# A change to a kernel

A Trainium2 kernel in Tile for eight cores. Each change is traced through the code before it is run; then its result is given, and at the end why.

## The reference

~~~python
import jax, jax.numpy as jnp
from jax import lax
import numpy as np
D_MODEL = 1024
BATCH = 1
SEQ = 1024
DEPTH = 1
CHUNK = 64
LEFT_CHUNKS = 8
BAND = (LEFT_CHUNKS + 1) * CHUNK
ATT_HEADS = 8
ATT_HEAD_DIM = 64
ATT_WIDTH = ATT_HEADS * ATT_HEAD_DIM
MAX_REL = 128
LRU_WIDTH = D_MODEL
LRU_BLOCKS = 16
LRU_BLOCK = LRU_WIDTH // LRU_BLOCKS
CONV_WIDTH = 4
LRU_C = 8.0
D_FF = 2816
N_SUB = 3
EPS = 1e-6
PROJ_SIZES = (ATT_WIDTH, ATT_WIDTH, ATT_WIDTH, LRU_WIDTH, LRU_WIDTH, D_MODEL, D_MODEL)
PROJ_WIDTH = sum(PROJ_SIZES)
kernel_name = "hybrid_chunked_attn_rglru_macaron_block"
def rmsnorm(x, g):
    xf = x.astype(jnp.float32)
    y = xf * lax.rsqrt(jnp.mean(xf * xf, axis=-1, keepdims=True) + EPS)
    return (y * g.astype(jnp.float32)).astype(x.dtype)
def modulate(h, shift, scale):
    return h * (1 + scale[:, None, :]) + shift[:, None, :]
def swiglu(h, w_gu, w_down):
    g, u = jnp.split(h @ w_gu, 2, axis=-1)
    return (jax.nn.silu(g) * u) @ w_down
def chunked_attention(q, k, v, rel_bias):
    b, s, _ = q.shape
    nc = s // CHUNK
    q = q.reshape(b, nc, CHUNK, ATT_HEADS, ATT_HEAD_DIM)
    k = k.reshape(b, nc, CHUNK, ATT_HEADS, ATT_HEAD_DIM)
    v = v.reshape(b, nc, CHUNK, ATT_HEADS, ATT_HEAD_DIM)
    pad = ((0, 0), (LEFT_CHUNKS, 0), (0, 0), (0, 0), (0, 0))
    kp, vp = jnp.pad(k, pad), jnp.pad(v, pad)
    kb = jnp.concatenate([kp[:, j:j + nc] for j in range(LEFT_CHUNKS + 1)], axis=2)
    vb = jnp.concatenate([vp[:, j:j + nc] for j in range(LEFT_CHUNKS + 1)], axis=2)
    scores = jnp.einsum('bnqhd,bnkhd->bhnqk', q, kb).astype(jnp.float32) * (ATT_HEAD_DIM ** -0.5)
    qi = jnp.arange(CHUNK)[:, None]
    kj = jnp.arange(BAND)[None, :]
    rel = jnp.clip(qi - kj + LEFT_CHUNKS * CHUNK, -MAX_REL, MAX_REL) + MAX_REL
    bias = rel_bias.astype(jnp.float32)[:, rel]
    scores = scores + bias[None, :, None, :, :]
    valid = (jnp.arange(nc)[:, None] - LEFT_CHUNKS + jnp.arange(BAND)[None, :] // CHUNK) >= 0
    scores = jnp.where(valid[None, None, :, None, :], scores, jnp.finfo(jnp.float32).min)
    p = jax.nn.softmax(scores, axis=-1).astype(v.dtype)
    out = jnp.einsum('bhnqk,bnkhd->bnqhd', p, vb)
    return out.reshape(b, s, ATT_WIDTH)
def causal_depthwise_conv(x, w, bias):
    rhs = w[:, None, :]
    y = lax.conv_general_dilated(x, rhs, window_strides=(1,), padding=[(CONV_WIDTH - 1, 0)],
                                 dimension_numbers=('NWC', 'WIO', 'NWC'),
                                 feature_group_count=x.shape[-1])
    return y + bias
def block_diag_linear(x, w, bias):
    b, s, _ = x.shape
    xb = x.reshape(b, s, LRU_BLOCKS, LRU_BLOCK)
    return jnp.einsum('bsnk,nkj->bsnj', xb, w).reshape(b, s, LRU_WIDTH) + bias
def rg_lru(x, w_a, b_a, w_x, b_x, lam):
    r = jax.nn.sigmoid(block_diag_linear(x, w_a, b_a).astype(jnp.float32))
    i = jax.nn.sigmoid(block_diag_linear(x, w_x, b_x).astype(jnp.float32))
    log_a = -LRU_C * r * jax.nn.softplus(-lam.astype(jnp.float32))
    a = jnp.exp(log_a)
    mult = jnp.sqrt(-jnp.expm1(2.0 * log_a))
    u = mult * (i * x.astype(jnp.float32))
    def combine(left, right):
        a1, b1 = left
        a2, b2 = right
        return a1 * a2, a2 * b1 + b2
    _, h = lax.associative_scan(combine, (a, u), axis=1)
    return h.astype(x.dtype)
def mixer(h, w_in, rel_bias, conv_w, conv_b, lru_wa, lru_ba, lru_wx, lru_bx, lru_lambda,
          w_att_o, w_rec_o, w_out):
    proj = h @ w_in
    idx = [int(v) for v in np.cumsum(PROJ_SIZES)[:-1]]
    q, k, v, xr, yr, g_att, g_rec = jnp.split(proj, idx, axis=-1)
    att = chunked_attention(q, k, v, rel_bias) @ w_att_o
    xr = causal_depthwise_conv(xr, conv_w, conv_b)
    rec = (rg_lru(xr, lru_wa, lru_ba, lru_wx, lru_bx, lru_lambda) * jax.nn.gelu(yr)) @ w_rec_o
    merged = jax.nn.sigmoid(g_att) * att + jax.nn.sigmoid(g_rec) * rec
    return merged @ w_out
def sandwich(x, fn, g_pre, g_post, shift, scale, gate, res_w):
    h = modulate(rmsnorm(x, g_pre), shift, scale)
    y = rmsnorm(fn(h), g_post)
    return x + res_w * gate[:, None, :] * y
def setup_float32(seed: int = 0) -> dict:
    key = jax.random.key(0)
    ks = jax.random.split(key, 24)
    L, D, F, W = DEPTH, D_MODEL, D_FF, LRU_WIDTH
    nrm = lambda k, shape, fan_in: jax.random.normal(k, shape, jnp.float32) * (fan_in ** -0.5)
    u = jax.random.uniform(ks[20], (L, W), jnp.float32, 0.9, 0.999)
    p = u ** (1.0 / LRU_C)
    lam = jnp.log(p) - jnp.log1p(-p)
    return {
        "x": jax.random.normal(ks[0], (BATCH, SEQ, D), jnp.float32),
        "c": jax.random.normal(ks[1], (BATCH, D), jnp.float32),
        "w_ada": nrm(ks[2], (L, D, N_SUB * 3 * D), D) * 0.5,
        "b_ada": 0.02 * jax.random.normal(ks[3], (L, N_SUB * 3 * D), jnp.float32),
        "norm_pre": 1.0 + 0.05 * jax.random.normal(ks[4], (L, N_SUB, D), jnp.float32),
        "norm_post": 1.0 + 0.05 * jax.random.normal(ks[5], (L, N_SUB, D), jnp.float32),
        "ffn1_w_gu": nrm(ks[6], (L, D, 2 * F), D),
        "ffn1_w_down": nrm(ks[7], (L, F, D), F),
        "w_in": nrm(ks[8], (L, D, PROJ_WIDTH), D),
        "rel_bias": 0.5 * jax.random.normal(ks[9], (L, ATT_HEADS, 2 * MAX_REL + 1), jnp.float32),
        "conv_w": nrm(ks[10], (L, CONV_WIDTH, W), CONV_WIDTH),
        "conv_b": 0.02 * jax.random.normal(ks[11], (L, W), jnp.float32),
        "lru_wa": nrm(ks[12], (L, LRU_BLOCKS, LRU_BLOCK, LRU_BLOCK), LRU_BLOCK),
        "lru_ba": 0.02 * jax.random.normal(ks[13], (L, W), jnp.float32),
        "lru_wx": nrm(ks[14], (L, LRU_BLOCKS, LRU_BLOCK, LRU_BLOCK), LRU_BLOCK),
        "lru_bx": 0.02 * jax.random.normal(ks[15], (L, W), jnp.float32),
        "lru_lambda": lam,
        "w_att_o": nrm(ks[16], (L, ATT_WIDTH, D), ATT_WIDTH),
        "w_rec_o": nrm(ks[17], (L, W, D), W),
        "w_out": nrm(ks[18], (L, D, D), D),
        "ffn2_w_gu": nrm(ks[19], (L, D, 2 * F), D),
        "ffn2_w_down": nrm(ks[21], (L, F, D), F),
    }
def reference_float32(x, c, w_ada, b_ada, norm_pre, norm_post, ffn1_w_gu, ffn1_w_down, w_in, rel_bias,
              conv_w, conv_b, lru_wa, lru_ba, lru_wx, lru_bx, lru_lambda, w_att_o, w_rec_o,
              w_out, ffn2_w_gu, ffn2_w_down):
    b = x.shape[0]
    c_act = jax.nn.silu(c)
    for l in range(DEPTH):
        mod = (c_act @ w_ada[l] + b_ada[l]).reshape(b, N_SUB, 3, D_MODEL)
        ffn1 = lambda h: swiglu(h, ffn1_w_gu[l], ffn1_w_down[l])
        mix = lambda h: mixer(h, w_in[l], rel_bias[l], conv_w[l], conv_b[l], lru_wa[l], lru_ba[l],
                              lru_wx[l], lru_bx[l], lru_lambda[l], w_att_o[l], w_rec_o[l], w_out[l])
        ffn2 = lambda h: swiglu(h, ffn2_w_gu[l], ffn2_w_down[l])
        x = sandwich(x, ffn1, norm_pre[l, 0], norm_post[l, 0], mod[:, 0, 0], mod[:, 0, 1], mod[:, 0, 2], 0.5)
        x = sandwich(x, mix, norm_pre[l, 1], norm_post[l, 1], mod[:, 1, 0], mod[:, 1, 1], mod[:, 1, 2], 1.0)
        x = sandwich(x, ffn2, norm_pre[l, 2], norm_post[l, 2], mod[:, 2, 0], mod[:, 2, 1], mod[:, 2, 2], 0.5)
    return x
_drawn_inputs = setup_float32
def setup_float32(seed=0):
    import zlib
    import numpy as np
    out = dict(_drawn_inputs(seed))
    spreads = {}
    factors = {'norm_post': 3.156, 'rel_bias': 3.193, 'conv_b': 3.043, 'lru_ba': 26.935, 'lru_bx': 8.0}
    for name, (base, spread) in spreads.items():
        noise = np.random.default_rng([zlib.crc32(name.encode()), seed]).standard_normal(out[name].shape)
        drawn = base * np.exp(spread * noise) if base else spread * noise
        out[name] = __import__('jax').numpy.asarray(drawn.astype(out[name].dtype))
    for name, factor in factors.items():
        out[name] = (out[name] * factor).astype(out[name].dtype)
    return out
def setup_inputs():
    return {k: jnp.asarray(v).astype(jnp.bfloat16) for k, v in setup_float32(0).items()}
def reference(**inputs):
    out = reference_float32(**{k: v.astype(jnp.float32) for k, v in inputs.items()})
    return jax.tree.map(lambda v: v.astype(jnp.bfloat16), out)
~~~

## The kernel

This version passes the check below.

~~~python
import concourse.bass as bass
from concourse import mybir
BF = mybir.dt.bfloat16
F32 = mybir.dt.float32
ACTF = mybir.ActivationFunctionType
ALU = mybir.AluOpType
AX = mybir.AxisListType
EIGHT = ("core_a", "core_b", "hbm")
D = 1024
DFF = 2816
FL = DFF // 8
EPS = 1e-6
NEG = -1.0e30
def input_shard_spec():
    return {
        "x": (None, EIGHT, None),
        "c": (None, EIGHT),
        "w_ada": (None, EIGHT, None),
        "rel_bias": (None, EIGHT, None),
        "conv_w": (None, None, EIGHT),
        "conv_b": (None, EIGHT),
        "lru_wa": (None, EIGHT, None, None),
        "lru_ba": (None, EIGHT),
        "lru_wx": (None, EIGHT, None, None),
        "lru_bx": (None, EIGHT),
        "lru_lambda": (None, EIGHT),
    }
def kernel(tc, ins, outs):
    nc = tc.nc
    out = outs[0]
    GROUP = [list(range(8))]
    pid = nc.sync.partition_id()
    from contextlib import ExitStack
    with ExitStack() as es:
        P = lambda name, bufs=1, **k: es.enter_context(tc.sbuf_pool(name=name, bufs=bufs, **k))
        dst = P("dst")
        cst = P("cst")
        wts = P("wts")
        reg = P("reg")
        work = P("work", 2)
        psum = es.enter_context(tc.psum_pool(name="mm", bufs=4))
        psum2 = es.enter_context(tc.psum_pool(name="mm2", bufs=2))
        es.enter_context(tc.manual_schedule(engines={mybir.EngineType.PE}))
        hta = dst.tile([128, 8, 8, 128], BF, name="hta")
        htb = dst.tile([128, 8, 8, 128], BF, name="htb")
        ract = dst.tile([128, 22, 128], BF, name="ract")
        rrec = dst.tile([128, 8, 128], BF, name="rrec")
        rg = dst.tile([128, 8, 256], BF, name="rg")
        ratt = dst.tile([128, 4, 128], BF, name="ratt")
        rmod0 = dst.tile([128, 8, 16], F32, name="rmod0")
        rmod1 = dst.tile([128, 8, 56], F32, name="rmod1")
        def after(dma, *insts):
            for i in insts:
                tc.add_manual_dep(dma.ins, i.ins.name, mybir.DependencyInfo(mybir.DependencyClass.Sync, mybir.DependencyReason.DATA),
                                  reason="load behind the exchange")
        def behind(inst, prev):
            tc.add_manual_dep(inst.ins, prev.ins.name, mybir.DependencyInfo(mybir.DependencyClass.NoSync, mybir.DependencyReason.DATA),
                              reason="issue order")
            return inst
        xb0 = cst.tile([128, 1024], BF, name="xb0")
        nc.sync.dma_start(out=xb0[:], in_=ins["x"][0])
        ccol = cst.tile([128, 1], BF, name="ccol")
        nc.scalar.dma_start(out=ccol[:], in_=ins["c"][0].rearrange("(p o) -> p o", o=1))
        rb = cst.tile([1, 257], BF, name="rb")
        rflip = cst.tile([128, 2], BF, name="rflip")
        ada = wts.tile([128, 9216], BF, name="ada", tag="A")
        nc.sync.dma_start(out=ada[:, 0:2048], in_=ins["w_ada"][0][:, 0:2048])
        vrow = cst.tile([128, 128], BF, name="vrow")
        nc.scalar.dma_start(out=vrow[0:72, :], in_=ins["b_ada"][0].rearrange("(j p) -> j p", p=128))
        nc.scalar.dma_start(out=vrow[72:96, :], in_=ins["norm_pre"][0].rearrange("s (j p) -> (s j) p", p=128))
        def load_gu(name):
            g = wts.tile([128, 8, FL], BF, name=name + "g", tag="wg")
            u = wts.tile([128, 8, FL], BF, name=name + "u", tag="wu")
            src = ins[name][0]
            d = nc.sync.dma_start(out=g[:], in_=src[:, bass.ds(pid * FL, FL)].rearrange("(k p) f -> p k f", p=128))
            second = lambda: nc.sync.dma_start(out=u[:], in_=src[:, bass.ds(pid * FL + DFF, FL)].rearrange("(k p) f -> p k f", p=128))
            return g, u, d, second
        def load_down(name, *behind):
            t = reg.tile([128, 22, 1024], BF, name=name, offset=0)
            src = ins[name][0].rearrange("(R t q) d -> t R q d", t=22, q=16)
            for a in range(22):
                after(nc.sync.dma_start(out=t[:, a, :], in_=src[a]), *behind)
            return t
        wg1, wu1, _, load_u1 = load_gu("ffn1_w_gu")
        nc.scalar.dma_start(out=vrow[96:120, :], in_=ins["norm_post"][0].rearrange("s (j p) -> (s j) p", p=128))
        vrow2 = cst.tile([8, 128], BF, name="vrow2")
        wina = wts.tile([128, 8, 384], BF, name="wina")
        winb = wts.tile([128, 8, 320], BF, name="winb")
        win = ins["w_in"][0]
        def load_win(dst_ap, base, n):
            d = nc.sync.dma_start(out=dst_ap, in_=win[:, bass.ds(pid * n + base, n)].rearrange("(k p) f -> p k f", p=128))
            after(d, lastac)
        def load_mixer():
            load_win(wina[:, :, 128:256], 1536, 128)
            load_win(wina[:, :, 0:64], 0, 64)
            load_win(wina[:, :, 64:128], 512, 64)
            load_win(wina[:, :, 256:384], 2560, 128)
            load_win(winb[:, :, 0:64], 1024, 64)
            load_win(winb[:, :, 64:192], 3584, 128)
            load_win(winb[:, :, 192:320], 4608, 128)
        ident = cst.tile([128, 128], BF, name="ident")
        anti = cst.tile([128, 128], BF, name="anti")
        halfi = cst.tile([128, 128], BF, name="halfi")
        ones = cst.tile([128, 128], BF, name="ones")
        nhalf = cst.tile([128, 1], F32, name="nhalf")
        warm = cst.tile([128, 1], F32, name="warm")
        nc.vector.memset(nhalf[:], -0.5)
        nc.scalar.activation(out=warm[:], in_=nhalf[:], func=ACTF.Silu)
        nc.vector.memset(ident[:], 0.0)
        nc.vector.memset(ones[:], 1.0)
        nc.vector.memset(anti[:], 0.0)
        nc.vector.memset(halfi[:], 0.0)
        for t, v, pat, base in ((ident, 1.0, -1, 0), (anti, 1.0, 1, -127), (halfi, 0.5, -1, 0)):
            nc.gpsimd.affine_select(out=t[:], in_=t[:], compare_op=ALU.not_equal, fill=v, base=base,
                                    pattern=[[pat, 128]], channel_multiplier=1)
        bh = cst.tile([128, 640], BF, name="bh")
        wab = cst.tile([128, 128], BF, name="wab")
        wxb = cst.tile([128, 128], BF, name="wxb")
        def load_small():
            nc.sync.dma_start(out=rflip[:], in_=ins["rel_bias"][0, 0, 0:256].rearrange("(a p) -> p a", p=128))
            nc.sync.dma_start(out=rb[:], in_=ins["rel_bias"][0])
            nc.sync.dma_start(out=vrow2[0:4, :], in_=ins["conv_w"][0])
            for i, n in enumerate(["conv_b", "lru_ba", "lru_bx", "lru_lambda"]):
                nc.sync.dma_start(out=vrow2[4 + i:5 + i, :], in_=ins[n][:, :])
            nc.gpsimd.memset(wab[:], 0.0)
            nc.gpsimd.memset(wxb[:], 0.0)
            for b in range(2):
                s = slice(64 * b, 64 * b + 64)
                nc.sync.dma_start(out=wab[s, s], in_=ins["lru_wa"][0, b])
                nc.sync.dma_start(out=wxb[s, s], in_=ins["lru_wx"][0, b])
        def position_bias():
            rrow = cst.tile([1, 768], BF, name="rrow")
            nc.vector.tensor_copy(out=rrow[:, 0:512], in_=rb[:, 256:257].to_broadcast([1, 512]))
            pfl = psum.tile([1, 256], F32, name="pfl", tag="mm")
            nc.tensor.matmul(pfl[:, 0:128], lhsT=rflip[:, 1:2], rhs=anti[:], start=True, stop=True)
            nc.tensor.matmul(pfl[:, 128:256], lhsT=rflip[:, 0:1], rhs=anti[:], start=True, stop=True)
            nc.vector.tensor_copy(out=rrow[:, 512:768], in_=pfl[:])
            rdram = nc.dram_tensor("rdram", [768], BF)
            nc.sync.dma_start(out=rdram[:].rearrange("(o n) -> o n", o=1), in_=rrow[:])
            hankel = bass.AP(tensor=rdram, offset=0, ap=[[1, 128], [1, 640]])
            nc.sync.dma_start(out=bh[:], in_=hankel)
        es.enter_context(tc.collective(
            replica_groups=GROUP,
            shared_outs=[hta[:], htb[:], ract[:], rrec[:], rg[:], ratt[:], rmod0[:], rmod1[:]],
            sems=25,
        ))
        cc = tc._current_collective
        semi = iter(cc.sems)
        def send(dst_ap, src_ap, acq, **kw):
            s = next(semi)
            inc = cc.remote_dma_broadcast_einops(dst_ap, src_ap, remote_sem=s, **kw)
            cc.wait_inc(s, inc, acquire=[acq])
        def rsqrt(ms):
            r = work.tile([128, 1], F32, name="rstd")
            nc.gpsimd.tensor_tensor(out=r[:], in0=ms, in1=nhalf[:], op=ALU.pow)
            return r
        PIECES = (0, 1, 2, 3)
        def keep_warm(n):
            pw = psum2.tile([128, 512], F32, name="pw", tag="ps")
            for i in range(n):
                nc.tensor.matmul(pw[:], lhsT=ident[:], rhs=xb0[:, 0:512], start=True, stop=True)
        def transposes(srcs, scl, shf, hsrc, ht):
            last = []
            for n, j in enumerate(PIECES):
                pt = psum.tile([128, 2, 128], F32, name="ptn", tag="mm")
                for k in range(2):
                    kk = 2 * j + k
                    for i, (xs, dg) in enumerate(srcs):
                        nc.tensor.matmul(pt[:, k, :], lhsT=xs[:, kk * 128:(kk + 1) * 128], rhs=dg[:], start=(i == 0), stop=(i == len(srcs) - 1))
                if scl is None:
                    eng = nc.scalar.copy if n % 2 else nc.vector.tensor_copy
                    last.append(eng(out=hsrc[:, 2 * j:2 * j + 2, :], in_=pt[:]))
                else:
                    for k in range(2):
                        kk = 2 * j + k
                        o = hsrc[:, kk, :]
                        sc, sf = scl[:, kk:kk + 1], shf[:, kk:kk + 1]
                        if n % 2:
                            last.append(nc.scalar.activation(out=o, in_=pt[:, k, :], func=ACTF.Identity, scale=sc, bias=sf))
                        else:
                            last.append(nc.vector.tensor_scalar(out=o, in0=pt[:, k, :], scalar1=sc, scalar2=sf, op0=ALU.mult, op1=ALU.add))
                dv = ht[:, :, 2 * j:2 * j + 2, :]
                send(dv.rearrange("p r k t -> p r (k t)"), hsrc[:, 2 * j:2 * j + 2, :].rearrange("p k t -> p (k t)"), dv,
                     repeat="R p f -> S p R f")
            return last
        cact = cst.tile([128, 1], BF, name="cact")
        nc.scalar.activation(out=cact[:], in_=ccol[:], func=ACTF.Silu)
        hs0 = work.tile([128, 8, 128], BF, name="hs", tag="hs", bufs=1)
        junk = work.tile([128, 1024], BF, name="junk", tag="junk", bufs=1)
        ss0 = cst.tile([128, 1], F32, name="ss0")
        nc.scalar.activation(out=junk[:], in_=xb0[:], func=ACTF.Square, accum_out=ss0[:])
        sxx = cst.tile([128, 1], F32, name="sxx0")
        nc.vector.tensor_scalar(out=sxx[:], in0=ss0[:], scalar1=1.0 / D, scalar2=EPS, op0=ALU.mult, op1=ALU.add)
        r0 = rsqrt(sxx[:])
        dg0 = work.tile([128, 128], BF, name="dgn")
        nc.vector.tensor_scalar_mul(out=dg0[:], in0=ident[:], scalar1=r0[:])
        def ada_piece(j0, j1, rm):
            n = j1 - j0
            pm = psum.tile([128, n], F32, name="pm", tag="mm")
            for j in range(n):
                nc.tensor.matmul(pm[:, j:j + 1], lhsT=ada[:, (j0 + j) * 128:(j0 + j + 1) * 128], rhs=cact[:], start=True, stop=True)
            sm = cst.tile([128, n], F32, name=f"sm{j0}")
            cp = nc.vector.tensor_copy(out=sm[:], in_=pm[:])
            send(rm[:], sm[:], rm[:], repeat="R p f -> S p R f")
            return cp
        smc = ada_piece(0, 16, rmod0)
        last0 = transposes([(xb0, dg0)], None, None, hs0, hta)
        after(load_u1(), *last0)
        mod = cst.tile([128, 72], F32, name="mod")
        scl0 = cst.tile([128, 8], F32, name="scl0")
        arrived = []
        def bulk1():
            d = nc.sync.dma_start(out=ada[:, 2048:9216], in_=ins["w_ada"][0][:, 2048:9216])
            after(d, *arrived)
            load_small()
            return load_down("ffn1_w_down", *arrived)
        wreco = wts.tile([128, 8, 1024], BF, name="wreco")
        watto = wts.tile([128, 4, 1024], BF, name="watto")
        pvec = psum.tile([128, 128], F32, name="pvec", tag="mm")
        nc.tensor.matmul(pvec[:, 0:120], lhsT=vrow[0:120, :], rhs=ident[0:120, 0:120], start=True, stop=True)
        vec = cst.tile([128, 128], F32, name="vec")
        nc.vector.tensor_copy(out=vec[:, 0:120], in_=pvec[:, 0:120])
        def mod_finish(j0, j1, rm):
            nc.vector.tensor_reduce(out=mod[:, j0:j1], in_=rm[:].rearrange("p r j -> p j r"), axis=AX.X, op=ALU.add)
            nc.vector.tensor_add(out=mod[:, j0:j1], in0=mod[:, j0:j1], in1=vec[:, j0:j1])
        scl = [scl0] + [cst.tile([128, 8], F32, name=f"scl{s}") for s in (1, 2)]
        gcol = [cst.tile([128, 8], F32, name=f"gcol{s}") for s in range(3)]
        grow = [cst.tile([128, 1024], BF, name=f"grow{s}") for s in range(3)]
        shf = [mod[:, 24 * s:24 * s + 8] for s in range(3)]
        def mk_scl(s):
            nc.vector.scalar_tensor_tensor(out=scl[s][:], in0=mod[:, 24 * s + 8:24 * s + 16], scalar=1.0,
                                           in1=vec[:, 72 + 8 * s:80 + 8 * s], op0=ALU.add, op1=ALU.mult)
        def mk_gate(s):
            nc.vector.scalar_tensor_tensor(out=gcol[s][:], in0=mod[:, 24 * s + 16:24 * s + 24], scalar=(0.5, 1.0, 0.5)[s],
                                           in1=vec[:, 96 + 8 * s:104 + 8 * s], op0=ALU.mult, op1=ALU.mult)
            dgg = work.tile([128, 8, 128], BF, name="dgg", tag="junk", bufs=1)
            nc.vector.tensor_tensor(out=dgg[:], in0=ident[:].unsqueeze(1).to_broadcast([128, 8, 128]),
                                    in1=gcol[s][:].unsqueeze(2).to_broadcast([128, 8, 128]), op=ALU.mult)
            pb = psum2.tile([128, 1024], F32, name="pb", tag="ps")
            for h in range(2):
                nc.tensor.matmul(pb[:, h * 512:(h + 1) * 512], lhsT=ones[:], rhs=dgg[:, 4 * h:4 * h + 4, :], start=True, stop=True)
            nc.scalar.copy(out=grow[s][:], in_=pb[:])
        mod_finish(0, 16, rmod0)
        mk_scl(0)
        for k in range(8):
                v = hta[:, :, k, :]
                i = nc.vector.tensor_scalar(out=v, in0=v, scalar1=scl[0][:, k:k + 1], scalar2=shf[0][:, k:k + 1], op0=ALU.mult, op1=ALU.add)
                if k == 0:
                    arrived.append(i)
        wd1 = bulk1()
        dcw = cst.tile([128, 4, 128], BF, name="dcw")
        hba = cst.tile([128, 2], F32, name="hba")
        sp = cst.tile([128, 1], F32, name="sp")
        ch = cst.tile([128, 1], F32, name="ch")
        nch = cst.tile([128, 1], F32, name="nch")
        def lru_vectors():
            pvec = psum.tile([128, 128], F32, name="pvec", tag="mm")
            nc.tensor.matmul(pvec[:, 0:8], lhsT=vrow2[:], rhs=ident[0:8, 0:8], start=True, stop=True)
            nc.vector.tensor_copy(out=vec[:, 120:128], in_=pvec[:, 0:8])
            for j in range(4):
                nc.vector.tensor_scalar_mul(out=dcw[:, j, :], in0=ident[:], scalar1=vec[:, 120 + j:121 + j])
            nc.vector.tensor_scalar_mul(out=hba[:], in0=vec[:, 125:127], scalar1=0.5)
            nc.scalar.activation(out=sp[:], in_=vec[:, 127:128], func=ACTF.Softplus, scale=-1.0)
            nc.vector.tensor_scalar_mul(out=ch[:], in0=sp[:], scalar1=-4.0)
            nc.vector.tensor_scalar_mul(out=nch[:], in0=sp[:], scalar1=2.0)
        TS = ((0, 8), (8, 16), (16, 22))
        def ffn_up(ht, wg, wu, hook=None, g_first=False):
            for i, (t0, t1) in enumerate(TS):
                if i == 2 and hook is not None:
                    hook()
                m = (t1 - t0) * 16
                cs = slice(t0 * 16, t1 * 16)
                pg = [psum.tile([128, 512], F32, name="pg", tag="mm") for _ in range(2)]
                pu = psum2.tile([128, 2, 512], F32, name="pu", tag="ps")
                gm = lambda k: [nc.tensor.matmul(pg[h][0:m, :], lhsT=wg[:, k, cs], rhs=ht[:, 4 * h:4 * h + 4, k, :], start=(k == 0), stop=(k == 7)) for h in range(2)]
                um = lambda k: [nc.tensor.matmul(pu[0:m, h, :], lhsT=wu[:, k, cs], rhs=ht[:, 4 * h:4 * h + 4, k, :], start=(k == 0), stop=(k == 7)) for h in range(2)]
                if i == 0 and g_first:
                    for f in (gm, um):
                        for k in range(8):
                            f(k)
                else:
                    for k in range(8):
                        gm(k)
                        um(k)
                ac = work.tile([128, 1024], BF, name="ac")
                for h in range(2):
                    sg = work.tile([128, 512], BF, name="sg")
                    nc.scalar.activation(out=sg[0:m, :], in_=pg[h][0:m, :], func=ACTF.Silu)
                    la = nc.vector.tensor_tensor(out=ac[0:m, h * 512:(h + 1) * 512], in0=pu[0:m, h, :], in1=sg[0:m, :], op=ALU.mult)
                dv = ract[:, t0:t1, :]
                send(dv, ac[0:m].rearrange("p (s f) -> p s f", s=8), dv, rearrange="R (t q) S f -> S (R q) t f", sizes=dict(q=16))
            return la
        def ffn_down(wd, hook=None):
            py = [psum.tile([128, 512], F32, name="py", tag="mm") for _ in range(2)]
            for i, (t0, t1, h) in enumerate(((0, 8, 0), (8, 16, 0), (0, 16, 1), (16, 22, 0), (16, 22, 1))):
                for t in range(t0, t1):
                    nc.tensor.matmul(py[h][:], lhsT=ract[:, t, :], rhs=wd[:, t, h * 512:(h + 1) * 512], start=(t == 0), stop=(t == 21))
                if hook is not None:
                    hook(i)
            return py
        def norm_chain(py, s, x_f, x_b, sxx, xname, final=False):
            ssy = work.tile([128, 2], F32, name="ssy", bufs=1)
            syy = work.tile([128, 2], F32, name="syy", bufs=1)
            sxy = work.tile([128, 2], F32, name="sxy", bufs=1)
            yg = work.tile([128, 1024], BF, name="yg", bufs=1)
            sy0 = work.tile([128, 1], F32, name="sy0", bufs=1)
            hcs = [slice(h * 512, (h + 1) * 512) for h in range(2)]
            def sq_y(h):
                junk = work.tile([128, 512], BF, name="junka", tag="junka")
                nc.scalar.activation(out=junk[:], in_=py[h][:], func=ACTF.Square, accum_out=ssy[:, h:h + 1])
            def gated(h):
                return nc.vector.tensor_tensor(out=yg[:, hcs[h]], in0=py[h][:], in1=grow[s][:, hcs[h]], op=ALU.mult)
            def cross(h):
                junk = work.tile([128, 512], BF, name="junkv", tag="junkv")
                nc.vector.scalar_tensor_tensor(out=junk[:], in0=yg[:, hcs[h]], scalar=2.0 / D, in1=x_b[:, hcs[h]],
                                               op0=ALU.mult, op1=ALU.mult, accum_out=sxy[:, h:h + 1])
            def sq_yg(h):
                junk = work.tile([128, 512], BF, name="junka", tag="junka")
                nc.scalar.activation(out=junk[:], in_=yg[:, hcs[h]], func=ACTF.Square, accum_out=syy[:, h:h + 1])
            sq_y(0)
            gated(0)
            nc.vector.tensor_scalar_add(out=sy0[:], in0=ssy[:, 0:1], scalar1=D * EPS)
            sq_y(1)
            gated(1)
            if not final:
                for h in range(2):
                    cross(h)
                    sq_yg(h)
            ms = work.tile([128, 1], F32, name="ms")
            nc.vector.tensor_scalar(out=ms[:], in0=ssy[:, 1:2], scalar1=sy0[:], scalar2=1.0 / D, op0=ALU.add, op1=ALU.mult)
            r = rsqrt(ms[:])
            if final:
                x3 = work.tile([128, 1024], BF, name=xname, tag="junk", bufs=1)
                for h in range(2):
                    hc = slice(h * 512, (h + 1) * 512)
                    nc.vector.scalar_tensor_tensor(out=x3[:, hc], in0=yg[:, hc], scalar=r[:], in1=x_f[:, hc], op0=ALU.mult, op1=ALU.add)
                return x3
            s2 = work.tile([128, 2], F32, name="s2", bufs=1)
            nc.vector.tensor_scalar(out=s2[:, 0:1], in0=syy[:, 0:1], scalar1=syy[:, 1:2], scalar2=1.0 / D, op0=ALU.add, op1=ALU.mult)
            nc.vector.tensor_add(out=s2[:, 1:2], in0=sxy[:, 0:1], in1=sxy[:, 1:2])
            t1 = work.tile([128, 1], F32, name="t1", bufs=1)
            nc.vector.tensor_scalar(out=t1[:], in0=s2[:, 0:1], scalar1=r[:], scalar2=s2[:, 1:2], op0=ALU.mult, op1=ALU.add)
            sxn = cst.tile([128, 1], F32, name="sx" + xname)
            nc.vector.tensor_scalar(out=sxn[:], in0=t1[:], scalar1=r[:], scalar2=sxx[:], op0=ALU.mult, op1=ALU.add)
            r2 = rsqrt(sxn[:])
            dga = work.tile([128, 128], BF, name="dgna")
            dgb = work.tile([128, 128], BF, name="dgnb")
            nc.vector.tensor_scalar(out=dga[:], in0=ident[:], scalar1=r[:], scalar2=r2[:], op0=ALU.mult, op1=ALU.mult)
            nc.vector.tensor_scalar_mul(out=dgb[:], in0=ident[:], scalar1=r2[:])
            return yg, r, [(yg, dga), (x_b, dgb)], sxn
        def mod_rest():
            ada_piece(16, 72, rmod1)
            lru_vectors()
            position_bias()
        def gates(i):
            if i in (1, 2):
                mk_gate(i - 1)
        lastac = ffn_up(hta, wg1, wu1, mod_rest, g_first=True)
        load_mixer()
        after(nc.sync.dma_start(out=watto[:], in_=ins["w_att_o"][0].rearrange("(p t) d -> p t d", t=4)), lastac)
        mod_finish(16, 72, rmod1)
        mk_scl(1)
        mk_scl(2)
        py1 = ffn_down(wd1, gates)
        wout = wts.tile([128, 8, 1024], BF, name="wout", tag="A")
        yg1, rr1, srcs, sxx1 = norm_chain(py1, 0, xb0, xb0, sxx, "x1")
        keep_warm(14)
        hs1 = work.tile([128, 8, 128], BF, name="hs", tag="hs", bufs=1)
        last1 = transposes(srcs, scl[1], shf[1], hs1, htb)
        x1 = cst.tile([128, 1024], F32, name="x1")
        after(nc.scalar.activation(out=warm[:], in_=nhalf[:], func=ACTF.Gelu_apprx_tanh), *last1)
        i = nc.vector.scalar_tensor_tensor(out=x1[:], in0=yg1[:], scalar=rr1[:], in1=xb0[:], op0=ALU.mult, op1=ALU.add)
        after(i, *last1)
        x1b = work.tile([128, 1024], BF, name="xbf", bufs=1)
        nc.vector.tensor_copy(out=x1b[:], in_=x1[:])
        wg2, wu2, d, load_u2 = load_gu("ffn2_w_gu")
        d = (d, load_u2())
        d = (nc.sync.dma_start(out=wreco[:], in_=ins["w_rec_o"][0].rearrange("(k p) d -> p k d", p=128)),) + d + (
            nc.sync.dma_start(out=wout[:], in_=ins["w_out"][0].rearrange("(k p) d -> p k d", p=128)),)
        for i in d:
            after(i, *last1)
        for r, c in ((slice(64, 128), slice(576, 640)), (slice(0, 64), slice(0, 64))):
            after(nc.vector.memset(bh[r, c], NEG), *last1)
        off = [0]
        def rt(shape, dt, name, nbuf=1):
            sz = 1
            for v in shape[1:]:
                sz *= v
            sz *= 4 if dt == F32 else 2
            sz = -(-sz // 32) * 32
            t = [reg.tile(shape, dt, name=f"{name}{i}", offset=off[0] + i * sz) for i in range(nbuf)]
            off[0] += sz * nbuf
            assert off[0] <= 22 * 2048, off[0]
            return t[0] if nbuf == 1 else t
        xrp = rt([128, 1028], BF, "xrp")
        xc = rt([128, 1024], BF, "xc")
        tr = rt([128, 1024], F32, "tr")
        aa = rt([128, 1024], F32, "aa")
        ti = rt([128, 1024], BF, "ti")
        sq = rt([128, 1024], BF, "sq")
        bb = rt([128, 1024], BF, "bb")
        gy = rt([128, 1024], BF, "gy")
        rec = rt([128, 1024], BF, "rec")
        qk = rt([128, 1024], BF, "qk")
        kp = rt([128, 1024], BF, "kp")
        vv = rt([128, 8, 128], BF, "vv")
        gs = rt([128, 8, 256], BF, "gs")
        ats = rt([64, 8, 128], BF, "ats")
        pe = rt([128, 640], BF, "pe", 2)
        pT = rt([128, 5, 128], BF, "pT", 2)
        after(nc.vector.memset(xrp[:, 0:4], 0.0), *last1)
        after(nc.vector.memset(kp[64:128, :], 0.0), *last1)
        after(nc.vector.memset(vv[:, :, 64:128], 0.0), *last1)
        keep_warm(8)
        pxr = [psum.tile([128, 512], F32, name="pxr", tag="mm") for _ in range(2)]
        pqk = [psum.tile([128, 512], F32, name="pqk", tag="mm") for _ in range(2)]
        pyr = psum2.tile([128, 2, 512], F32, name="pyr", tag="ps")
        for k in range(8):
            for lo, pp in ((128, (pxr[0][:], pxr[1][:])), (0, (pqk[0][:], pqk[1][:])), (256, (pyr[:, 0, :], pyr[:, 1, :]))):
                for h in range(2):
                    nc.tensor.matmul(pp[h], lhsT=wina[:, k, lo:lo + 128], rhs=htb[:, 4 * h:4 * h + 4, k, :], start=(k == 0), stop=(k == 7))
        nc.vector.tensor_copy(out=xrp[:, 4:516], in_=pxr[0][:])
        nc.scalar.copy(out=xrp[:, 516:1028], in_=pxr[1][:])
        for h in range(2):
            hs = slice(h * 512, (h + 1) * 512)
            nc.scalar.activation(out=qk[:, hs], in_=pqk[h][:], func=ACTF.Copy, scale=0.125)
            nc.vector.tensor_copy(out=kp[0:64, hs], in_=pqk[h][64:128, :])
        nc.scalar.activation(out=gy[:], in_=pyr[:].rearrange("p h f -> p (h f)"), func=ACTF.Gelu_apprx_tanh)
        def vproj(R):
            pv = psum.tile([128, 320], F32, name="pv", tag="mm")
            for k in range(8):
                nc.tensor.matmul(pv[:], lhsT=htb[:, R, k, :], rhs=winb[:, k, :], start=(k == 0), stop=(k == 7))
            nc.vector.tensor_copy(out=vv[:, R, 0:64], in_=pv[:, 0:64].rearrange("p (q t) -> p t q", t=4))
            return nc.scalar.activation(out=gs[:, R, :], in_=pv[:, 64:320], func=ACTF.Tanh, scale=0.5)
        span = lambda R: (max(0, R - 4), R + 1 - max(0, R - 4))
        def scores(R):
            b0, nb = span(R)
            nk = nb * 128
            j0 = (b0 - (R - 4)) * 128
            ps = psum2.tile([128, 640], F32, name="ps", tag="ps")
            for a, b in ((0, min(nk, 512)), (512, nk)):
                if b <= a:
                    continue
                nc.tensor.matmul(ps[:, a:b], lhsT=qk[:, R * 128:(R + 1) * 128], rhs=kp[:, b0 * 128 + a:b0 * 128 + b], start=True, stop=False)
                nc.tensor.matmul(ps[:, a:b], lhsT=anti[:], rhs=bh[:, j0 + a:j0 + b], start=False, stop=True)
            nm = work.tile([128, 1], F32, name="nm")
            nc.vector.reduce_max(out=nm[:], in_=ps[:, 0:nk], axis=AX.X, negate=True)
            su = work.tile([128, 1], F32, name="su")
            ex = nc.scalar.activation(out=pe[R % 2][:, 0:nk], in_=ps[:, 0:nk], func=ACTF.Exp, bias=nm[:], accum_out=su[:])
            ri = work.tile([128, 1], F32, name="ri")
            nc.vector.reciprocal(out=ri[:], in_=su[:])
            dg = work.tile([128, 128], BF, name="dga")
            nc.vector.tensor_scalar_mul(out=dg[:], in0=ident[:], scalar1=ri[:])
            return dg, su, ex
        def ptrans(R, dg):
            b0, nb = span(R)
            for a, b in ((0, min(nb, 4)), (4, nb)):
                if b <= a:
                    continue
                ptp = psum.tile([128, 4, 128], F32, name="ptp", tag="mm")
                for kb in range(a, b):
                    nc.tensor.matmul(ptp[:, kb - a, :], lhsT=pe[R % 2][:, kb * 128:(kb + 1) * 128], rhs=dg[:], start=True, stop=True)
                if a == 0:
                    nc.scalar.copy(out=pT[R % 2][:, a:b, :], in_=ptp[:, 0:b - a, :])
                else:
                    nc.vector.tensor_copy(out=pT[R % 2][:, a:b, :], in_=ptp[:, 0:b - a, :])
        def pvmul(R):
            b0, nb = span(R)
            po = psum.tile([128, 128], F32, name="po", tag="mm")
            for kb in range(nb):
                nc.tensor.matmul(po[:], lhsT=vv[:, b0 + kb, :], rhs=pT[R % 2][:, kb, :], start=(kb == 0), stop=(kb == nb - 1))
            nc.vector.tensor_copy(out=ats[:, R, :], in_=po[0:64, :])
        vproj(0)
        for h in range(2):
            pc = psum.tile([128, 512], F32, name="pc", tag="mm")
            for j in range(4):
                nc.tensor.matmul(pc[:], lhsT=dcw[:, j, :], rhs=xrp[:, h * 512 + 1 + j:h * 512 + 513 + j], start=(j == 0), stop=(j == 3))
            nc.vector.tensor_scalar_add(out=xc[:, h * 512:(h + 1) * 512], in0=pc[:], scalar1=vec[:, 124:125])
        dgs = {}
        dgs[0], _, ex0 = scores(0)
        t1 = vproj(1)
        last = []
        for h in range(2):
            hs = slice(h * 512, (h + 1) * 512)
            for w, o, b in ((wab, tr, 0), (wxb, ti, 1)):
                pr = psum.tile([128, 512], F32, name="pr", tag="mm")
                nc.tensor.matmul(pr[:], lhsT=w[:], rhs=xc[:, hs], start=True, stop=True)
                behind(nc.scalar.activation(out=o[:, hs], in_=pr[:], func=ACTF.Tanh, scale=0.5, bias=hba[:, b:b + 1]), t1)
        dgs[1], _, ex1 = scores(1)
        for h in range(2):
            hs = slice(h * 512, (h + 1) * 512)
            nc.scalar.activation(out=aa[:, hs], in_=tr[:, hs], func=ACTF.Tanh, scale=nch[:], bias=nch[:])
        root = nc.scalar.activation(out=sq[:], in_=aa[:], func=ACTF.Sqrt)
        pre = nc.scalar.activation(out=warm[:], in_=nhalf[:], func=ACTF.Exp)
        for i in (pre, ex0, ex1):
            behind(i, root)
        for R in (2, 3, 4):
            behind(vproj(R), pre)
        for h in range(2):
            hs = slice(h * 512, (h + 1) * 512)
            nc.vector.scalar_tensor_tensor(out=xc[:, hs], in0=ti[:, hs], scalar=1.0, in1=xc[:, hs], op0=ALU.add, op1=ALU.mult)
            nc.vector.tensor_scalar_add(out=tr[:, hs], in0=aa[:, hs], scalar1=1.0)
            nc.vector.reciprocal(out=tr[:, hs], in_=tr[:, hs])
            nc.vector.tensor_scalar(out=aa[:, hs], in0=tr[:, hs], scalar1=2.0, scalar2=-1.0, op0=ALU.mult, op1=ALU.add)
            nc.gpsimd.tensor_tensor(out=xc[:, hs], in0=xc[:, hs], in1=sq[:, hs], op=ALU.mult)
            nc.gpsimd.tensor_tensor(out=bb[:, hs], in0=tr[:, hs], in1=xc[:, hs], op=ALU.mult)
        for R in range(8):
            ptrans(R, dgs[R])
            if R + 2 < 8:
                dgs[R + 2], su7, _ = scores(R + 2)
            if R < 2:
                hs = slice(R * 512, (R + 1) * 512)
                nc.vector.tensor_tensor_scan(out=tr[:, hs], data0=aa[:, hs], data1=bb[:, hs], initial=tr[:, 511:512] if R else 0.0, op0=ALU.mult, op1=ALU.add)
                nc.gpsimd.tensor_tensor(out=rec[:, hs], in0=tr[:, hs], in1=gy[:, hs], op=ALU.mult)
            if R == 2:
                send(rrec[:], rec[:].rearrange("p (s f) -> p s f", s=8), rrec[:], rearrange="R p S f -> S p R f")
            if R + 5 < 8:
                vproj(R + 5)
            if R == 3:
                send(rg[:], gs[:], rg[:], rearrange="R p S f -> S p R f")
            if R >= 1:
                pvmul(R - 1)
        pvmul(7)
        send(ratt[:], ats[:], ratt[:], rearrange="R (t q) S f -> S (R q) t f", sizes=dict(q=16))
        nc.scalar.activation(out=warm[:], in_=su7[:], func=ACTF.Silu)
        prec = psum2.tile([128, 2, 512], F32, name="prec", tag="ps")
        m12 = [work.tile([128, 1024], BF, name=f"m{i}", bufs=1) for i in range(2)]
        for h in range(2):
            for k in range(8):
                nc.tensor.matmul(prec[:, h, :], lhsT=rrec[:, k, :], rhs=wreco[:, k, h * 512:(h + 1) * 512], start=(k == 0), stop=(k == 7))
        g4 = lambda ap: ap.rearrange("p (r f) -> p r f", r=4)
        for h in range(2):
            nc.vector.scalar_tensor_tensor(out=g4(m12[0][:, h * 512:(h + 1) * 512]), in0=rg[:, 4 * h:4 * h + 4, 128:256], scalar=1.0,
                                           in1=g4(prec[:, h, :]), op0=ALU.add, op1=ALU.mult)
        mgT = work.tile([128, 8, 128], BF, name="mgT", bufs=1)
        for h in range(2):
            pa = psum.tile([128, 512], F32, name="pa", tag="mm")
            for t in range(4):
                nc.tensor.matmul(pa[:], lhsT=ratt[:, t, :], rhs=watto[:, t, h * 512:(h + 1) * 512], start=(t == 0), stop=(t == 3))
            nc.vector.scalar_tensor_tensor(out=g4(m12[1][:, h * 512:(h + 1) * 512]), in0=rg[:, 4 * h:4 * h + 4, 0:128], scalar=1.0,
                                           in1=g4(pa[:]), op0=ALU.add, op1=ALU.mult)
        for h in range(2):
            pt = psum.tile([128, 4, 128], F32, name="ptm", tag="mm")
            for k in range(4):
                kk = 4 * h + k
                for i in range(2):
                    nc.tensor.matmul(pt[:, k, :], lhsT=m12[i][:, kk * 128:(kk + 1) * 128], rhs=halfi[:], start=(i == 0), stop=(i == 1))
            nc.vector.tensor_copy(out=mgT[:, 4 * h:4 * h + 2, :], in_=pt[:, 0:2, :])
            nc.scalar.copy(out=mgT[:, 4 * h + 2:4 * h + 4, :], in_=pt[:, 2:4, :])
        py2 = [psum.tile([128, 512], F32, name="py2", tag="mm") for _ in range(2)]
        for k0, h in ((0, 0), (0, 1), (4, 0), (4, 1)):
            for k in range(k0, k0 + 4):
                nc.tensor.matmul(py2[h][:], lhsT=mgT[:, k, :], rhs=wout[:, k, h * 512:(h + 1) * 512], start=(k == 0), stop=(k == 7))
        yg2, rr2, srcs, sxx2 = norm_chain(py2, 1, x1, x1b, sxx1, "x2")
        keep_warm(14)
        hs2 = work.tile([128, 8, 128], BF, name="hs", tag="hs", bufs=1)
        last2 = transposes(srcs, scl[2], shf[2], hs2, hta)
        x2 = cst.tile([128, 1024], F32, name="x2")
        after(nc.vector.scalar_tensor_tensor(out=x2[:], in0=yg2[:], scalar=rr2[:], in1=x1[:], op0=ALU.mult, op1=ALU.add), *last2)
        wd2 = load_down("ffn2_w_down", *last2)
        keep_warm(7)
        ffn_up(hta, wg2, wu2, lambda: mk_gate(2))
        py3 = ffn_down(wd2)
        x3 = norm_chain(py3, 2, x2, None, None, "x3", final=True)
        ov = out[0].rearrange("(r p) d -> p r d", p=128)
        for h in range(2):
            o3 = htb[:, 4 * h:4 * h + 4].rearrange("p r k t -> p (r k t)").rearrange("p (r f) -> p r f", r=8)
            send(o3, x3[:, h * 512:(h + 1) * 512], o3, repeat="R p f -> S p R f")
            nc.sync.dma_start(out=ov[:, :, h * 512:(h + 1) * 512], in_=o3)
~~~

## The check

Each version is built for the chip and then run in the instruction-level simulator with its race detector on. The run must end, and the outputs must be finite and agree with the reference within bounds. A version can fail by a data race, a semaphore race, a deadlock, NaN or inf, wrong values, a read of memory that it has not written, or a refusal by the build. The simulator fills memory that was never written with NaN and refuses most reads of bytes that still belong to an earlier tile. Tile gives a tile its slot at its first write; tiles of one tag take their slots in the order in which the code first writes them, while other ready work may be reordered; a deadlock over slots is found when the kernel is built. The race detector takes semaphore waits and drains, with what follows from them, as order. Queue order serves between TensorE's matmuls and transposes, except in the row-tile case below; on another engine it does not order a compute instruction's write after an earlier compute instruction's read, whatever the distance. It also counts as data races, when nothing orders them, two engines on one PSUM bank and 32-partition quadrant, reads included; two matmuls from different row tiles of one tiling mode into one bank and quadrant; and two Pool instructions in which different Q7 cores both read or both write the same 16 partitions, the cores being counted from each operand's start partition. A wait on an engine's compute instruction covers its earlier compute instructions. Most reads of SBUF or PSUM bytes last written under another tensor's name are refused, padding included.

## Change 1, to the kernel above

~~~diff
--- before.py
+++ after.py
@@ -130,7 +130,8 @@
                 nc.sync.dma_start(out=wxb[s, s], in_=ins["lru_wx"][0, b])
         def position_bias():
             rrow = cst.tile([1, 768], BF, name="rrow")
-            nc.vector.tensor_copy(out=rrow[:, 0:512], in_=rb[:, 256:257].to_broadcast([1, 512]))
+            rr = nc.vector.tensor_copy(out=rrow[:, 0:512], in_=rb[:, 256:257].to_broadcast([1, 512]))
+            behind(rr, last0[2])
             pfl = psum.tile([1, 256], F32, name="pfl", tag="mm")
             nc.tensor.matmul(pfl[:, 0:128], lhsT=rflip[:, 1:2], rhs=anti[:], start=True, stop=True)
             nc.tensor.matmul(pfl[:, 128:256], lhsT=rflip[:, 0:1], rhs=anti[:], start=True, stop=True)
@@ -461,9 +462,10 @@
                 for kb in range(a, b):
                     nc.tensor.matmul(ptp[:, kb - a, :], lhsT=pe[R % 2][:, kb * 128:(kb + 1) * 128], rhs=dg[:], start=True, stop=True)
                 if a == 0:
-                    nc.scalar.copy(out=pT[R % 2][:, a:b, :], in_=ptp[:, 0:b - a, :])
+                    tail = nc.scalar.copy(out=pT[R % 2][:, a:b, :], in_=ptp[:, 0:b - a, :])
                 else:
                     nc.vector.tensor_copy(out=pT[R % 2][:, a:b, :], in_=ptp[:, 0:b - a, :])
+            return tail
         def pvmul(R):
             b0, nb = span(R)
             po = psum.tile([128, 128], F32, name="po", tag="mm")
@@ -477,52 +479,51 @@
                 nc.tensor.matmul(pc[:], lhsT=dcw[:, j, :], rhs=xrp[:, h * 512 + 1 + j:h * 512 + 513 + j], start=(j == 0), stop=(j == 3))
             nc.vector.tensor_scalar_add(out=xc[:, h * 512:(h + 1) * 512], in0=pc[:], scalar1=vec[:, 124:125])
         dgs = {}
-        dgs[0], _, ex0 = scores(0)
-        t1 = vproj(1)
-        last = []
-        for h in range(2):
+        def gate_mm(h):
             hs = slice(h * 512, (h + 1) * 512)
             for w, o, b in ((wab, tr, 0), (wxb, ti, 1)):
                 pr = psum.tile([128, 512], F32, name="pr", tag="mm")
                 nc.tensor.matmul(pr[:], lhsT=w[:], rhs=xc[:, hs], start=True, stop=True)
-                behind(nc.scalar.activation(out=o[:, hs], in_=pr[:], func=ACTF.Tanh, scale=0.5, bias=hba[:, b:b + 1]), t1)
+                nc.scalar.activation(out=o[:, hs], in_=pr[:], func=ACTF.Tanh, scale=0.5, bias=hba[:, b:b + 1])
+        dgs[0], _, ex0 = scores(0)
+        gate_mm(0)
+        t1 = vproj(1)
+        gate_mm(1)
         dgs[1], _, ex1 = scores(1)
         for h in range(2):
             hs = slice(h * 512, (h + 1) * 512)
-            nc.scalar.activation(out=aa[:, hs], in_=tr[:, hs], func=ACTF.Tanh, scale=nch[:], bias=nch[:])
-        root = nc.scalar.activation(out=sq[:], in_=aa[:], func=ACTF.Sqrt)
-        pre = nc.scalar.activation(out=warm[:], in_=nhalf[:], func=ACTF.Exp)
-        for i in (pre, ex0, ex1):
-            behind(i, root)
-        for R in (2, 3, 4):
-            behind(vproj(R), pre)
+            nc.scalar.activation(out=bb[:, hs], in_=tr[:, hs], func=ACTF.Tanh, scale=nch[:], bias=nch[:])
+        root = behind(nc.scalar.activation(out=sq[:], in_=bb[:], func=ACTF.Sqrt, scale=0.25), t1)
+        pre = behind(nc.scalar.activation(out=warm[:], in_=nhalf[:], func=ACTF.Exp), root)
+        behind(ex0, pre)
+        behind(ex1, pre)
+        for R in (2, 3, 4, 5):
+            behind(vproj(R), ex1)
         for h in range(2):
             hs = slice(h * 512, (h + 1) * 512)
+            behind(nc.scalar.activation(out=aa[:, hs], in_=tr[:, hs], func=ACTF.Exp, scale=ch[:], bias=ch[:]), ex1)
             nc.vector.scalar_tensor_tensor(out=xc[:, hs], in0=ti[:, hs], scalar=1.0, in1=xc[:, hs], op0=ALU.add, op1=ALU.mult)
-            nc.vector.tensor_scalar_add(out=tr[:, hs], in0=aa[:, hs], scalar1=1.0)
-            nc.vector.reciprocal(out=tr[:, hs], in_=tr[:, hs])
-            nc.vector.tensor_scalar(out=aa[:, hs], in0=tr[:, hs], scalar1=2.0, scalar2=-1.0, op0=ALU.mult, op1=ALU.add)
             nc.gpsimd.tensor_tensor(out=xc[:, hs], in0=xc[:, hs], in1=sq[:, hs], op=ALU.mult)
-            nc.gpsimd.tensor_tensor(out=bb[:, hs], in0=tr[:, hs], in1=xc[:, hs], op=ALU.mult)
         for R in range(8):
-            ptrans(R, dgs[R])
             if R + 2 < 8:
                 dgs[R + 2], su7, _ = scores(R + 2)
+            tail = ptrans(R, dgs[R])
             if R < 2:
                 hs = slice(R * 512, (R + 1) * 512)
+                nc.vector.scalar_tensor_tensor(out=bb[:, hs], in0=aa[:, hs], scalar=1.0, in1=xc[:, hs], op0=ALU.add, op1=ALU.mult)
                 nc.vector.tensor_tensor_scan(out=tr[:, hs], data0=aa[:, hs], data1=bb[:, hs], initial=tr[:, 511:512] if R else 0.0, op0=ALU.mult, op1=ALU.add)
                 nc.gpsimd.tensor_tensor(out=rec[:, hs], in0=tr[:, hs], in1=gy[:, hs], op=ALU.mult)
             if R == 2:
                 send(rrec[:], rec[:].rearrange("p (s f) -> p s f", s=8), rrec[:], rearrange="R p S f -> S p R f")
-            if R + 5 < 8:
-                vproj(R + 5)
+            if R + 6 < 8:
+                vproj(R + 6)
             if R == 3:
                 send(rg[:], gs[:], rg[:], rearrange="R p S f -> S p R f")
             if R >= 1:
                 pvmul(R - 1)
         pvmul(7)
         send(ratt[:], ats[:], ratt[:], rearrange="R (t q) S f -> S (R q) t f", sizes=dict(q=16))
-        nc.scalar.activation(out=warm[:], in_=su7[:], func=ACTF.Silu)
+        behind(nc.scalar.activation(out=warm[:], in_=nhalf[:], func=ACTF.Silu), tail)
         prec = psum2.tile([128, 2, 512], F32, name="prec", tag="ps")
         m12 = [work.tile([128, 1024], BF, name=f"m{i}", bufs=1) for i in range(2)]
         for h in range(2):
~~~

### Trace

Step 1. The hunks, in order.
- `position_bias`: the copy into `rrow[:, 0:512]` gains a NoSync edge behind `last0[2]`.
- `ptrans`: returns the ScalarE copy into `pT[R % 2]` as `tail`.
- `gate_mm(h)` replaces the inline gate loop. Order becomes scores(0), gate_mm(0), vproj(1), gate_mm(1), scores(1). The gate Tanh edges behind `t1` go.
- The T = tanh result moves from `aa` (F32) to `bb` (BF), and Sqrt gains scale 0.25. `root` goes behind `t1`, `pre` behind `root`, `ex0` and `ex1` behind `pre`. vproj 2..5 go behind `ex1`.
- `aa` is now an Exp with `ch`. The add, reciprocal and affine on VectorE go, as does the Pool multiply into `bb`.
- Main loop: `scores(R + 2)` moves before `ptrans(R)`, touching `pe[R % 2]`, tags `ps`, `mm`, `dga`. `bb` is formed on VectorE before the scan. vproj runs at R + 6.
- The closing Silu reads `nhalf` instead of `su7` and goes behind `tail`.

Step 2. `behind(rr, last0[2])`. In `transposes`, n = 2 takes `nc.vector.tensor_copy` since `n % 2` is 0, so both ends are VectorE. `last0` is assigned before `ffn_up(..., mod_rest, ...)` calls `position_bias`. The edge points backward in the trace, so no cycle arises.

Step 3. The algebra. With s = `sp`, `ch` = -4s and `nch` = 2s, and `tr` = 2r - 1. The reference has log_a = -8rs = -4s(1 + tr), which is exactly `ch*tr + ch`, so `aa` = a. T = tanh(2s(1 + tr)) = (1 - a)/(1 + a), so 1/(1 + T) = (1 + a)/2. The old input was sqrt(T) * (1 + ti) * xc / (1 + T). The new one is (a + 1) * 0.5 sqrt(T) * (1 + ti) * xc, with sqrt(0.25 T) = 0.5 sqrt(T). Equal. T in bf16 costs a relative error of up to about 2^-8, halved by the root; `sq` was bf16 already. The recurrence values hold.

Step 4. Who writes `bb` and `aa` before their reads? `bb` is written by Tanh for h = 0, 1 and then read whole by Sqrt. The loop's `scalar_tensor_tensor` overwrites it at R = 0, 1, a tracked WAR across engines. `aa` is written by Exp before the VectorE reads. `tr` is read by that Exp before the scan writes `tr`, also tracked. `ch` is a [128, 1] F32 tile written in `lru_vectors`. All operands are SBUF tiles starting at partition 0, so the two-input VectorE instruction has equal quadrants. Closed by these lines.

Step 5. Can the new edges lock the `mm` slots (4)? First writes in order: pv0, pc, pc, pr, pr, pv1, pr, pr, pv2, pv3, pv4, pv5, then ptp. pv2..pv5 fill all four slots until their ScalarE Tanh, which waits for `ex1`. `ex1` needs `pre`, `root`, both `bb` Tanhs, all the `pr` Tanhs and `t1`, plus scores(1) matmuls. Those matmuls precede vproj(2) on TensorE, and none of the list needs a later `mm` slot. After `ex1` the slots drain. The chain is acyclic.

Step 6. The `ps` tag (2 slots): scores(0) and scores(1) hold both. scores(2) needs `ex0` and its reduce finished, and `ex0` waits only for `pre`. No later TensorE work is needed. Acyclic.

Step 7. The `dga` tag has 2 slots. dg(0) and dg(1) fill them, and scores(2) now wants a third before ptrans(0) is traced. Does that stall? dg(2) is written on VectorE and waits for ptrans(0)'s matmuls. Those need dg(0), `pe[0]` and an `mm` slot, not dg(2). `ri`, `su` and `nm` slots free on earlier VectorE and ScalarE reads. No lock here.

Step 8. The same move seen from `pe`. `pe = rt([128, 640], BF, "pe", 2)` gives two fixed tiles, chosen by `R % 2`. `scores` writes `pe[R % 2][:, 0:nk]` and `ptrans` reads `pe[R % 2][:, kb*128:(kb+1)*128]`. Before the loop, ex0 writes `pe[0][:, 0:128]` and ex1 writes `pe[1][:, 0:256]`.
Trip R = 0: scores(2) has span (0, 3), nk = 384, and its Exp writes `pe[0][:, 0:384]`. Then ptrans(0) reads `pe[0][:, 0:128]`. Is block 0's data still there? The trace has the write first, so the tracked dependency is a RAW on scores(2): ptrans(0) waits for the overwriting Exp. The old order read first and gave the Exp a WAR.

Step 9. A middle trip, R = 3: scores(5) has span (1, 5) and writes `pe[1][:, 0:640]`. ptrans(3) has span (0, 4) and reads 0:512 of it, multiplied by diag 1/su(3). The columns even name key blocks 1..4 while pvmul(3) pairs them with `vv` blocks 0..3. Trip R = 5: scores(7) overwrites `pe[1]` before ptrans(5). Trips R = 6 and 7 call no scores, so these read their own data. Six of eight query blocks, 0 to 5, get probabilities of the block two later, with the wrong normaliser.

Step 10. Would this instead be a race, NaN or unwritten read? Every read lies inside what scores(R+2) wrote: 128 ≤ 384, 256 ≤ 512, 384 ≤ 640, and so on. The values are finite exponentials, and `su` is at least about 1 because the row maximum gives exp(0). Tile orders each write and read pair. So the result is finite and the same on every schedule.

Step 11. Is the error large enough? `ats` feeds `ratt`, then `pa`, then `m12[1]`, which is half of the merged mixer sum for tokens 0..767. The softmax rows belong to other queries, and their sums no longer come to 1. The norm_post factor 3.156 magnifies the mixer branch, so the deviation is far above bf16 noise.

Step 12. The rest. vproj: R = 1 before gates, 2..5 ahead, then 6 and 7 at R = 0, 1. `gs` is complete before the send at R = 3, and `vv[7]` before pvmul(7). `pT[0]` is rewritten in ptrans(2), traced after pvmul(0) at R = 1. `tail` is always set because a = 0 always occurs, and Silu behind it is ScalarE to ScalarE.

Step 13. The ranking: no build refusal, lock or race follows from the printed lines. The certain fault is the swap of `scores(R + 2)` and `ptrans(R)` over a two-deep `pe`. The run should end with finite but wrong attention for six query blocks.

Verdict before the run: it gives wrong values (chance of passing: 3 in 100).

### Result

The version gave wrong values.

~~~text
AssertionError: relative error 2.464450e-01 > 2e-2
assert 0.24644501493611895 < 0.02
~~~

## Trying a fix

Steps 8 and 9 found it: relative error 0.24644501493611895 against 0.02 is `scores(R + 2)` overwriting `pe[R % 2]` before `ptrans(R)` reads it. The new order keeps three blocks live, so a third `pe` tile and index `R % 3` cure it without reversing the swap.

~~~diff
--- before.py
+++ after.py
@@ -408,5 +408,5 @@
         gs = rt([128, 8, 256], BF, "gs")
         ats = rt([64, 8, 128], BF, "ats")
-        pe = rt([128, 640], BF, "pe", 2)
+        pe = rt([128, 640], BF, "pe", 3)
         pT = rt([128, 5, 128], BF, "pT", 2)
         after(nc.vector.memset(xrp[:, 0:4], 0.0), *last1)
@@ -448,5 +448,5 @@
             nc.vector.reduce_max(out=nm[:], in_=ps[:, 0:nk], axis=AX.X, negate=True)
             su = work.tile([128, 1], F32, name="su")
-            ex = nc.scalar.activation(out=pe[R % 2][:, 0:nk], in_=ps[:, 0:nk], func=ACTF.Exp, bias=nm[:], accum_out=su[:])
+            ex = nc.scalar.activation(out=pe[R % 3][:, 0:nk], in_=ps[:, 0:nk], func=ACTF.Exp, bias=nm[:], accum_out=su[:])
             ri = work.tile([128, 1], F32, name="ri")
             nc.vector.reciprocal(out=ri[:], in_=su[:])
@@ -461,5 +461,5 @@
                 ptp = psum.tile([128, 4, 128], F32, name="ptp", tag="mm")
                 for kb in range(a, b):
-                    nc.tensor.matmul(ptp[:, kb - a, :], lhsT=pe[R % 2][:, kb * 128:(kb + 1) * 128], rhs=dg[:], start=True, stop=True)
+                    nc.tensor.matmul(ptp[:, kb - a, :], lhsT=pe[R % 3][:, kb * 128:(kb + 1) * 128], rhs=dg[:], start=True, stop=True)
                 if a == 0:
                     tail = nc.scalar.copy(out=pT[R % 2][:, a:b, :], in_=ptp[:, 0:b - a, :])
~~~

`scores(R + 2)` now writes the tile last read by `ptrans(R - 1)`, one trip earlier, so each block keeps its own probabilities. The `rt` total rises from 39968 to 41248 bytes, below the asserted 45056. The third `dga` tile still waits for `ptrans(R)`, whose matmuls do not need it. The remaining risk is a smaller numeric error or a schedule-dependent fault that the large error hid; the recurrence algebra checks out, so a pass is likely. Chance of passing: 90 in 100.

The patched version passed the check.

The run confirms that the two-deep `pe` was the fault and that the reordered loop passes with three; the patched version was not run on a chip. The patch cures the fault and keeps `scores(R + 2)` ahead of `ptrans(R)`. Its price is 1,280 more bytes per partition of the region at offset 0, whose 45,056 bytes the down-projection weights already span. `dga` still has two slots, so the scaling diagonal of block R + 2 waits for the matmuls of `ptrans(R)`.

## Why change 1 failed

The rule that decides comes from the code and Tile: a read depends on the last write traced before it. `ptrans(R)` was thus correctly synchronised, but to another block's Exp, and no race was reported. Before the change `ptrans(R)` was traced ahead of `scores(R + 2)`, so two buffers were enough.

A chip would compute the same wrong attention (not run), because the program itself orders the overwrite before the read.

The trace in hindsight. Steps 8 and 9 decided it, by following the buffer by hand at R = 0, 3 and 5. Step 10 rightly made the result finite.

Step 12 is false in "R = 1 before gates": the code has `gate_mm(0)`, `t1 = vproj(1)`, `gate_mm(1)`, so vproj(1) stands between the two gates. The forecast does not rest on it. Step 5 says too much with "all the `pr` Tanhs": by its data and edges `ex1` needs only the two of them that write `tr`, since `root` reads `bb`, which is made from `tr` and not from `ti`. Its conclusion stands.

The first run ended in a value comparison, which settles the slot doubts of steps 5, 6 and 7: the build found no deadlock over `mm`, `ps` or the two `dga` slots. The patched version passed with those slot counts unchanged, and it retains the recurrence of step 3, so that rewrite is within the bound.

To carry over. When a producer call is moved ahead of the consumer of an earlier trip, count how many results are live at once and compare that with the modulus of any hand-indexed buffer. Tile will order the overwrite and the later read without complaint.
